# Transformer layer: gated recurrent and differential attention branches, then convolutional gated feed-forward

A Trainium2 kernel in raw Bass, and a series of changes to it. Each change is traced through the code, then its result is given.

The kernel runs one layer over 256 tokens of width 2048. Weights stream as units through a four-slot ring: SP loads `raw`, the scalar engine writes `w_hi`, the vector engine writes `w_lo`, and PE multiplies with both parts and increments `pe_done` once per unit. Five loops follow each other: the mix projections with both attention branches, the branch projections, the output product, the up projection with its convolution, and the down product. PE accumulates in the eight banks of `ps`, which the scalar and vector engines read out, while gpsimd computes inverse roots and gate scans. Every order between engines is a counted semaphore, and several of these semaphores get initial increments so that the first turn of a loop can start.

## The inputs

The reference program's inputs, by name, type and shape:

~~~text
x: float32 [1, 256, 2048]
g_pre_mix: float32 [1, 2048]
w_in: float32 [1, 2048, 18448]
b_gates: float32 [1, 16]
m_conv_w: float32 [1, 4, 4096]
m_conv_b: float32 [1, 4096]
m_head_norm: float32 [1, 2048]
lambda_q1: float32 [1, 128]
lambda_k1: float32 [1, 128]
lambda_q2: float32 [1, 128]
lambda_k2: float32 [1, 128]
a_head_norm: float32 [1, 2048]
w_branch_m: float32 [1, 2048, 2048]
w_branch_a: float32 [1, 2048, 2048]
w_out: float32 [1, 2048, 2048]
g_post_mix: float32 [1, 2048]
g_pre_ffn: float32 [1, 2048]
w_up: float32 [1, 2048, 11264]
ffn_conv_w: float32 [1, 3, 11264]
ffn_conv_b: float32 [1, 11264]
w_down: float32 [1, 5632, 2048]
g_post_ffn: float32 [1, 2048]
~~~

## The kernel

This version passes the check below. Parts that the changes do not touch are left out, as marked.

~~~python
from contextlib import ExitStack
import numpy as np
import concourse.bass as bass
from concourse import mybir
F32 = mybir.dt.float32
F32R = mybir.dt.float32r
ALU = mybir.AluOpType
ACT = mybir.ActivationFunctionType
AX_X = mybir.AxisListType.X
ds = bass.ds
P = 128
T = 256
TB = T // P
D = 2048
KT = D // P
HEADS = 8
HD = D // HEADS
QKD = 128
DFF = 5632
FT = DFF // P
CHUNK = 64
EPS = 1e-6
LAM_INIT = 0.2
SCALE_A = float(QKD) ** -0.5
M_Q, M_K, M_V, M_O = 0, D, 2 * D, 3 * D
M_IF = 4 * D
A_Q = M_IF + 2 * HEADS
A_K, A_V, G_M, G_A = A_Q + D, A_Q + 2 * D, A_Q + 3 * D, A_Q + 4 * D
RING = 4
UNIT = 1024
LOOKAHEAD = 3
UNITS_CHUNK = KT // 2
TURNS_MIX, U_MIX = 4, 8 * UNITS_CHUNK
TURNS_BR, U_BR = 4, 3 * UNITS_CHUNK
TURNS_OUT, U_OUT = KT // 4, 8
TURNS_UP, U_UP = DFF // 512, 2 * UNITS_CHUNK
TURNS_DOWN, U_DOWN = FT // 4, 8
BASE_MIX = 0
BASE_BR = BASE_MIX + TURNS_MIX * U_MIX
BASE_OUT = BASE_BR + TURNS_BR * U_BR
BASE_UP = BASE_OUT + TURNS_OUT * U_OUT
BASE_DOWN = BASE_UP + TURNS_UP * U_UP
UNITS = BASE_DOWN + TURNS_DOWN * U_DOWN
C_MCW, C_MCB = 0, 128
C_GPM, C_GMH, C_GAH, C_GPF = 160, 176, 192, 208
C_FCW, C_FCB = 224, 488
C_ALL = 576
X_MS, S_MS = 0, 4
S_ID, S_ALIBI, S_TRI, S_SLOPE, S_ALL = 0, 128, 512, 640, 648
def shape_constants():
    c = np.zeros((P, S_ALL), np.float32)
    c[:, S_ID:S_ID + P] = np.eye(P)
    q = P + np.arange(P)[:, None]
    k = np.arange(T)[None, :]
    late = np.where(k // CHUNK <= q // CHUNK, -np.abs(q - k), -1e30)
    c[:, S_ALIBI:S_ALIBI + P] = late[:, P:]
    c[:, S_ALIBI + P:S_ALIBI + P + T] = late
    s, t = np.arange(P)[:, None], np.arange(P)[None, :]
    c[:, S_TRI:S_TRI + P] = np.where(s <= t, 0.0, -1e30)
    c[:, S_SLOPE:S_SLOPE + HEADS] = 2.0 ** (-8.0 * np.arange(1, HEADS + 1) / HEADS) / SCALE_A
    return c
def build_layer(nc, x, g_pre_mix, w_in, b_gates, m_conv_w, m_conv_b, m_head_norm, lambda_q1, lambda_k1,
# ... lines 63 to 68 left out
    gates_dram = nc.dram_tensor("gates_dram", [T, 2 * HEADS], F32, kind="Internal").ap()
    rows_dram = nc.dram_tensor("rows_dram", [3, HEADS, T], F32, kind="Internal").ap()
    ctx = ExitStack()
    with ctx:
        def sb(name, shape, dt=F32, stack=ctx):
            return stack.enter_context(nc.sbuf_tensor(name, shape, dt))
        def sem(name):
            return ctx.enter_context(nc.semaphore(name))
        raw = sb("raw", [P, RING, UNIT])
        w_hi = sb("w_hi", [P, RING, UNIT], F32R)
        w_lo = sb("w_lo", [P, RING, UNIT], F32R)
        h_hi = sb("h_hi", [P, KT, T], F32R)
        h_lo = sb("h_lo", [P, KT, T], F32R)
        chan = sb("chan", [P, C_ALL])
        shp = sb("shp", [P, S_ALL])
        stat = sb("stat", [P, 16])
        terms = sb("terms", [P, 3, 4])
        ident = shp[:, S_ID:S_ID + P]
        mix = ExitStack()
        gm = sb("gm", [P, KT, T], stack=mix)
        hm_hi = sb("hm_hi", [P, KT, T], F32R, stack=mix)
        hm_lo = sb("hm_lo", [P, KT, T], F32R, stack=mix)
        ha_hi = sb("ha_hi", [P, KT, T], F32R, stack=mix)
# ... lines 92 to 130 left out
        ps = ctx.enter_context(nc.psum_tensor("ps", [P, 8, 512], F32))
# ... lines 132 to 219 left out
        def tile_bank(k):
            return (4, 5, 6, 7, 2, 3, 4, 5)[k // 2]
        def units_done(n):
            return n + 1 + RING
        @block.sync
        def _(sp):
            def load(n, slot, dst_src):
                sp.wait_ge(raw_free, n + 1)
                dst, src = dst_src
                sp.dma_start(dst, src).then_inc(raw_loaded[slot], 16)
            def chunk_unit(u, view, col):
                k = 2 * (u % UNITS_CHUNK)
                return raw[:, u % RING, :].rearrange("p (k c) -> p k c", k=2), view[:, k:k + 2, ds(col, 512)]
# ... lines 233 to 244 left out
            with sp.Fori(1, TURNS_OUT + 1) as turn:
                for u in range(U_OUT):
                    half = u % 2 * UNIT
                    load(turn * U_OUT + (BASE_OUT - U_OUT + u), u % RING,
                         (raw[:, u % RING:u % RING + 1, :], w_out_v[:, ds(turn * 4 + (u // 2 - 4), 1), half:half + UNIT]))
            with sp.Fori(1, TURNS_UP + 1) as turn:
                for u in range(U_UP):
                    col = turn * 512 + ((DFF if u >= UNITS_CHUNK else 0) - 512)
                    load(turn * U_UP + (BASE_UP - U_UP + u), u % RING, chunk_unit(u, w_up_v, col))
            with sp.Fori(1, TURNS_DOWN + 1) as turn:
# ... lines 255 to 261 left out
            sp.wait_ge(stored, 16 * TB)
        @block.gpsimd
        def _(pool):
            steps = [0]
            def then(ins):
                steps[0] += 1
                ins.then_inc(pool_step, 1)
                pool.wait_ge(pool_step, steps[0])
            def root(out_ap, in_ap, eps):
                n = out_ap.shape[1]
                nc.gpsimd.tensor_tensor(out_ap, in_ap, terms[:, eps, 0:n], ALU.add)
                pool.drain()
                return nc.gpsimd.tensor_tensor(out_ap, out_ap, terms[:, 0, 0:n], ALU.pow)
            nc.gpsimd.memset(ones[:], 1.0)
            nc.gpsimd.memset(terms[:, 0, :], -0.5)
            nc.gpsimd.memset(terms[:, 1, :], EPS)
            then(nc.gpsimd.memset(terms[:, 2, :], 1e-37))
            for b in range(TB):
                pool.wait_ge(x_ms, b + 1)
                root(stat[:, X_MS + 2 + b:X_MS + 3 + b], stat[:, X_MS + b:X_MS + b + 1], 1).then_inc(x_rs, 1)
            buf = og[:].rearrange("p t c -> p (t c)")
            buf2 = attnT[:].rearrange("p j c -> p (j c)")
            PADS = 128
            a0, a1 = buf[0:HEADS, 0:384], buf[0:HEADS, 384:768]
            iT = buf[0:HEADS, 768:1024]
            g0, g1 = buf2[0:HEADS, 0:384], buf2[0:HEADS, 384:768]
            then(nc.gpsimd.memset(buf[0:HEADS, 0:768], 0.0))
            then(nc.gpsimd.memset(buf2[0:HEADS, 0:768], 0.0))
            pool.wait_ge(gates_log, 1)
            fpre = gts[:, :, HEADS:2 * HEADS]
            then(nc.gpsimd.tensor_scalar(fpre, fpre, 0.0, None, ALU.min))
            then(nc.gpsimd.tensor_tensor(fpre, fpre, gtmp[:], ALU.subtract))
            pool.dma_start(gates_dram.rearrange("(b p) n -> p b n", p=P), gts[:]).then_inc(gate_io, 16)
            pool.wait_ge(gate_io, 16)
# ... lines 296 to 308 left out
            for k in (1, 2, 4, 8, 16, 32, 64, 128):
# ... lines 310 to 312 left out
                src, dst = dst, src
            then(nc.gpsimd.tensor_tensor(F, F, src[:, PADS:], ALU.add))
            then(nc.gpsimd.tensor_scalar(F, F, -40.0, None, ALU.max))
            then(nc.gpsimd.tensor_scalar(src[:, PADS:], src[:, PADS:], -1.0, None, ALU.mult))
            pool.dma_start(rows_dram[0], src[:, PADS:]).then_inc(gate_io2, 16)
            pool.wait_ge(gate_io2, 16)
# ... lines 319 to 327 left out
                    for b in range(TB):
                        pool.dma_start(um[:, which, b, :], rows_dram[1 + which][:, b * P:(b + 1) * P].rearrange("h p -> p h")
                                       ).then_inc(gates_ready, 16)
                        pool.wait_ge(gates_ready, 32 + 16 * (2 * which + b))
            with pool.Fori(0, TURNS_MIX) as g:
                pool.wait_ge(a_ss, g + 1)
                root(ss[:, 4:8], ss[:, 0:4], 1).then_inc(a_rs, 1)
                pool.wait_ge(m_d2, g + 1)
                pool.wait_ge(m_ss, g + 1)
                den = den2[:].rearrange("p j b -> p (j b)")
                nc.gpsimd.tensor_tensor(den, den, terms[:, 1, :], ALU.mult)
                pool.drain()
                nc.gpsimd.tensor_tensor(ss[:, 8:12], ss[:, 8:12], den, ALU.add)
                pool.drain()
                root(ss[:, 12:16], ss[:, 8:12], 2).then_inc(m_rs, 1)
            def inverse_root(column, ready, count, done):
                pool.wait_ge(ready, count)
                root(stat[:, column + 2:column + 3], stat[:, column:column + 1], 1).then_inc(done, 1)
            for b in range(TB):
                inverse_root(S_MS + b, mix_ms, b + 1, mix_rs)
            for b in range(TB):
                inverse_root(X_MS + b, x_ms, TB + b + 1, x_rs)
            for b in range(TB):
                inverse_root(S_MS + b, mix_ms, TB + b + 1, mix_rs)
        @block.scalar
        def _(scalar):
            def copy(out_ap, in_ap, scale=1.0):
                return nc.scalar.activation(out_ap, in_ap, ACT.Copy, scale=scale)
            def split(n4, n, slot):
                scalar.wait_ge(raw_loaded[slot], n4 * 16 + 16)
                scalar.wait_ge(pe_done, n + 1)
                copy(w_hi[:, slot, :], raw[:, slot, :]).then_inc(hi_done, 1)
            def split_ahead(turn, per_turn, base, u):
                u += LOOKAHEAD
                split(turn * (per_turn // RING) + (base + u) // RING, turn * per_turn + (base + u), u % RING)
            def banks(lo, n, k):
                return ps[:, lo:lo + n, :].rearrange("p b (t c) -> p (b t) c", c=k)
            def norm_tiles(count, gain):
                for k in range(KT):
                    if k % 2 == 0:
                        scalar.wait_ge(h_psum, (count + k) // 2 + 1)
                    ins = copy(h_hi[:, k, :], ps[:, tile_bank(k), k % 2 * T:k % 2 * T + T],
                               scale=chan[:, gain + k:gain + k + 1])
                    if k % 2:
                        ins.then_inc(h_hi_done, 1)
            def mean_square(b, src, junk, column, done):
                nc.scalar.activation(junk, src, ACT.Square, scale=float(D) ** -0.5,
                                     accum_out=stat[:, column + b:column + b + 1]).then_inc(done, 1)
            nc.scalar.sem_inc(read_act, 2)
            nc.scalar.sem_inc(ga_read, 1)
            scalar.dma_start(shp[:], consts).then_inc(shp_loaded, 16)
            stage = prob[:].rearrange("p a b -> p (a b)").rearrange("p (k c) -> p k c", c=P)
            for row, (k, vec) in ((0, (1, m_conv_b)), (32, (1, g_pre_mix)), (48, (1, m_head_norm)), (64, (1, a_head_norm)),
                                  (80, (1, g_pre_ffn)), (0, (5, ffn_conv_b))):
                n = vec.shape[1] // P
                scalar.dma_start(stage[row:row + n, k, :], vec[0].rearrange("(r c) -> r c", c=P)).then_inc(rows_loaded, 16)
            scalar.dma_start(stage[:, 0, :], m_conv_w[0].rearrange("j (r c) -> (j r) c", c=P)).then_inc(rows_loaded, 16)
# ... lines 385 to 392 left out
            for b in range(TB):
                scalar.wait_ge(x_loaded[b], 16)
                mean_square(b, gm[:].rearrange("p (b k) t -> p b (k t)", b=TB)[:, b, :],
                            ps[:, 4 * b:4 * b + 4, :].rearrange("p b c -> p (b c)"), X_MS, x_ms)
            scalar.wait_ge(chanT, 1)
            copy(chan[:, 0:400], ps[:, 0, 0:400])
# ... lines 399 to 413 left out
            def conv_terms(g, c, pair, dst, tiles):
                for t in tiles:
                    tile = g * 4 + (t + (KT if c == 4 else 0))
                    nc_in = ps[:, 2 * pair + t // 2, t % 2 * T:t % 2 * T + T]
                    ins = nc.scalar.activation(dst[:, t, :], nc_in, ACT.Identity, bias=chan[:, ds(tile + C_MCB, 1)],
                                               scale=chan[:, ds(tile + (C_MCW + 96), 1)])
                ins.then_inc(conv_bias, 1)
            with scalar.Fori(0, TURNS_MIX) as g:
                for u in range(U_MIX):
# ... lines 423 to 466 left out
                    if u in (33, 41):
                        dst = qT if u == 33 else kT
                        scalar.wait_ge(conv_sum, g * 4 + (2 if u == 33 else 4))
                        nc.scalar.activation(prob[:].rearrange("p a b -> p (a b)")[:, 0:4 * T],
                                             dst[:].rearrange("p t c -> p (t c)"), ACT.Tanh, scale=0.5).then_inc(conv_tanh, 1)
# ... lines 472 to 481 left out
                    if u == 50:
                        scalar.wait_ge(m_num, g + 1)
                        for j in range(2):
                            for b in range(TB):
                                ins = nc.scalar.activation(on[:, b, j, :], ps[:, 6 + j, b * HD:b * HD + HD], ACT.Square,
                                                           scale=float(HD) ** -0.5, accum_out=ss[:, 8 + 2 * j + b:9 + 2 * j + b])
                        nc.scalar.activation(floor2[:], um[:, 1, :, ds(g * 2, 2)].rearrange("p b j -> p j b"), ACT.Exp,
                                             scale=-2.0).then_inc(m_ss, 1)
                    if u == 55:
                        scalar.wait_ge(pe_done, g * U_MIX + units_done(u))
                        nc.scalar.activation(og[:], banks(0, 2, T), ACT.Tanh, scale=0.5).then_inc(read_act, 1)
                    if u == 56:
                        scalar.wait_ge(m_gated, g + 2)
                        tmp = prob[:].rearrange("p a b -> p (a b)")[:, 0:4 * T].rearrange("p (t c) -> p t c", c=T)
                        for t in range(4):
                            ins = nc.scalar.activation(hm_hi[:, ds(g * 4 + t, 1), :], tmp[:, t:t + 1, :], ACT.Copy,
                                                       scale=chan[:, ds(g * 4 + (C_GMH + t), 1)])
                        ins.then_inc(m_hi, 1)
                    if u == 63:
                        scalar.wait_ge(pe_done, g * U_MIX + units_done(u))
                        nc.scalar.activation(gm[:, ds(g * 4, 4), :], banks(2, 2, T), ACT.Tanh, scale=0.5).then_inc(read_act, 1)
            with scalar.Fori(0, TURNS_BR) as g:
                for u in range(U_BR):
                    split_ahead(g, U_BR, BASE_BR, u)
                    if u == 7:
                        scalar.wait_ge(pe_done, g * U_BR + units_done(BASE_BR + u))
                        scalar.wait_ge(y_ready, g + 1)
                        nc.scalar.activation(ga[:], banks(4, 2, T), ACT.Tanh, scale=0.5).then_inc(ga_read, 1)
            def rows_phase(turns, per_turn, base, src, scale, last_phase):
                for k in range(2):
                    copy(ks_hi[:, k:k + 1, :], src[:, k:k + 1, :], scale=scale).then_inc(ks_h, 1)
                def turn(g, last):
                    for u in range(per_turn):
                        if not (last and last_phase and u + LOOKAHEAD >= per_turn):
                            split_ahead(g, per_turn, base, u)
                        k = u // 2 + 2
                        if u % 2 == 0 and not (last and k >= 4):
                            copy(ks_hi[:, k % RING:k % RING + 1, :], src[:, ds(g * 4 + k, 1), :], scale=scale).then_inc(ks_h, 1)
                with scalar.Fori(0, turns - 1) as g:
                    turn(g, False)
                turn(turns - 1, True)
            scalar.wait_ge(y_ready, TURNS_BR + 1)
            scalar.dma_start(x1[:], x_v).then_inc(xres_loaded, 16)
            scalar.dma_start(gpost[:], g_post_mix[0].partition_broadcast(P)).then_inc(gpost_loaded, 16)
            rows_phase(TURNS_OUT, U_OUT, BASE_OUT, y, 0.5, False)
            for b in range(TB):
                scalar.wait_ge(pe_done, units_done(BASE_UP - 1))
                mean_square(b, ps[:, 4 * b:4 * b + 4, :].rearrange("p b c -> p (b c)"), xn[:, b, :], S_MS, mix_ms)
            for b in range(TB):
                scalar.wait_ge(x1_ready, b + 1)
                mean_square(b, x1[:, b, :], xn[:, b, :], X_MS, x_ms)
            norm_tiles(KT, C_GPF)
            def up_terms(g, first_tile, pair, dst):
                for t in range(4):
                    tile = g * 4 + (first_tile + t)
                    ins = nc.scalar.activation(dst[:, t, :], ps[:, 2 * pair + t // 2, t % 2 * T:t % 2 * T + T], ACT.Identity,
                                               bias=chan[:, ds(tile + C_FCB, 1)], scale=chan[:, ds(tile + (C_FCW + 176), 1)])
                ins.then_inc(up_bias, 1)
            with scalar.Fori(0, TURNS_UP) as g:
                for u in range(U_UP):
                    split_ahead(g, U_UP, BASE_UP, u)
                    if u == 7:
                        scalar.wait_ge(pe_done, g * U_UP + units_done(BASE_UP + u))
                        scalar.wait_ge(act_ready, g + 1)
                        up_terms(g, 0, 0, gate)
                    if u == 8:
                        scalar.wait_ge(gate_read, g + 2)
                        nc.scalar.activation(poly[:, 0:4, :], gate[:, 0:4, :], ACT.Square).then_inc(gate_sq, 1)
                    if u == 10:
                        scalar.wait_ge(gate_arg, g + 1)
                        nc.scalar.activation(poly[:, 0:4, :], poly[:, 0:4, :], ACT.Tanh,
                                             scale=(2.0 / np.pi) ** 0.5).then_inc(gate_tanh, 1)
                    if u == 15:
                        scalar.wait_ge(pe_done, g * U_UP + units_done(BASE_UP + u))
                        up_terms(g, FT, 1, gate[:, 4:8, :])
            scalar.wait_ge(act_ready, TURNS_UP + 1)
            scalar.dma_start(gpost[:], g_post_ffn[0].partition_broadcast(P)).then_inc(gpost_loaded, 16)
            rows_phase(TURNS_DOWN, U_DOWN, BASE_DOWN, act, 1.0, True)
            for b in range(TB):
                scalar.wait_ge(pe_done, units_done(UNITS - 1))
                mean_square(b, ps[:, 4 * b:4 * b + 4, :].rearrange("p b c -> p (b c)"), xn[:, b, :], S_MS, mix_ms)
        @block.vector
        def _(vec):
            def stt(out_ap, in0, scalar, in1, op0, op1):
                return nc.vector.scalar_tensor_tensor(out=out_ap, in0=in0, scalar=scalar, in1=in1, op0=op0, op1=op1)
            def split(n, slot):
                vec.wait_ge(hi_done, n + 1)
                nc.vector.tensor_tensor(w_lo[:, slot, :], raw[:, slot, :], w_hi[:, slot, :].bitcast(F32),
                                        ALU.subtract).then_inc(lo_done, 1)
            def split_ahead(turn, per_turn, base, u):
                u += LOOKAHEAD
                split(turn * per_turn + (base + u), u % RING)
            def norm_tiles(count, gain):
                for k in range(KT):
                    if k % 2 == 0:
                        vec.wait_ge(h_hi_done, (count + k) // 2 + 1)
                    stt(h_lo[:, k, :], ps[:, tile_bank(k), k % 2 * T:k % 2 * T + T], chan[:, gain + k:gain + k + 1],
                        h_hi[:, k, :].bitcast(F32), ALU.mult, ALU.subtract).then_inc(h_done, 1)
            nc.vector.sem_inc(raw_free, RING)
            for starts_at_one in (m_gated, y_ready, bm_read, ba_read, gate_read, val_read, act_ready):
                nc.vector.sem_inc(starts_at_one, 1)
            vec.wait_ge(chan_raw, 1)
            nc.vector.tensor_scalar(chan[:, C_GMH:C_GMH + KT], chan[:, C_GMH:C_GMH + KT], 0.5, None, ALU.mult)
            nc.vector.tensor_scalar(chan[:, C_GAH:C_GAH + KT], chan[:, C_GAH:C_GAH + KT], 1.0 - LAM_INIT, None,
                                    ALU.mult).then_inc(chan_ready, 1)
            xin = gm[:].rearrange("p (b k) t -> p b (k t)", b=TB)
            for b in range(TB):
                vec.wait_ge(x_rs, b + 1)
                nc.vector.tensor_scalar(xin[:, b, :], xin[:, b, :], stat[:, X_MS + 2 + b:X_MS + 3 + b], None,
                                        ALU.mult).then_inc(xn_ready, 1)
            vec.wait_ge(wif_h, 1)
            wif_raw = v[:, 0, 0:KT * 2 * HEADS].rearrange("p (k c) -> p k c", c=2 * HEADS)
# ... lines 594 to 599 left out
            nc.vector.tensor_tensor(gts[:], ps[:, 7, 0:4 * HEADS].rearrange("p (b c) -> p b c", b=TB),
                                    gbias[:].unsqueeze(1).broadcast_to([P, TB, 2 * HEADS]), ALU.add).then_inc(gates_sb, 1)
            lams = on[:].rearrange("p a b c -> p (a b c)")
            nc.vector.tensor_tensor(lams[:, 512:768], lams[:, 0:256], lams[:, 256:512], ALU.mult)
            vec.drain()
            nc.vector.reduce_sum(lam[:, 0:2], lams[:, 512:768].rearrange("p (a c) -> p a c", a=2), AX_X).then_inc(lam_dots, 1)
            vec.wait_ge(gates_exp, 1)
            nc.vector.tensor_scalar(gtmp[:], gtmp[:], 1.0, None, ALU.add).then_inc(gates_abs, 1)
            vec.wait_ge(lam_exp, 1)
            stt(lam[:, 2:3], lam[:, 1:2], -LAM_INIT, lam[:, 0:1], ALU.add, ALU.subtract)
# ... lines 610 to 613 left out
            def conv_taps(g, c, pair, dst, tiles, taps, first_tile, weight, stride):
                for j in range(1, taps):
                    for t in tiles:
                        tile = g * 4 + (first_tile + t)
                        off = t % 2 * T
                        ins = stt(dst[:, t, j:], ps[:, 2 * pair + t // 2, off:off + T - j],
                                  chan[:, ds(tile + (weight + (taps - 1 - j) * stride), 1)], dst[:, t, j:], ALU.mult, ALU.add)
                    if j < taps - 1:
                        vec.drain()
                return ins
            with vec.Fori(0, TURNS_MIX) as g:
                for u in range(U_MIX):
                    split_ahead(g, U_MIX, BASE_MIX, u)
                    if u in (18, 19):
# ... lines 628 to 634 left out
                        vec.drain()
                        nc.vector.tensor_scalar(mx[:, j, :, :], mx[:, j, :, :], -SCALE_A, None, ALU.mult).then_inc(a_max, 1)
                    if u in (20, 21):
                        j = u - 20
# ... lines 639 to 649 left out
                    if u == 26:
                        vec.wait_ge(a_rs, g + 1)
                        for j in range(2):
                            for b in range(TB):
# ... lines 654 to 671 left out
                    if u in (34, 42):
                        dst = (qT if u == 34 else kT)[:].rearrange("p t c -> p (t c)")
                        vec.wait_ge(conv_tanh, g * 2 + (1 if u == 34 else 2))
                        stt(dst, flat[:, 0:4 * T], 1.0, dst, ALU.add, ALU.mult).then_inc(qk_ready, 1)
                    if u == 42:
                        vec.drain()
# ... lines 678 to 691 left out
                    if u == 50:
# ... lines 693 to 697 left out
                        vec.wait_ge(m_ss, g + 1)
                        nc.vector.tensor_tensor(den2[:], den2[:], floor2[:], ALU.max).then_inc(m_d2, 1)
                    if u == 51:
                        vec.wait_ge(m_rs, g + 1)
                        for j in range(2):
                            for b in range(TB):
# ... lines 704 to 706 left out
                    if u == 56:
                        vec.wait_ge(m_onT, g + 1)
                        vec.wait_ge(read_act, g * 6 + 7)
                        stt(flat[:, 0:4 * T].rearrange("p (a b) -> p a b", a=2), og[:].rearrange("p (a t) c -> p a (t c)", a=2),
                            1.0, ps[:, 4:6, :], ALU.add, ALU.mult).then_inc(m_gated, 1)
                    if u == 57:
                        vec.wait_ge(m_hi, g + 1)
                        tmp = flat[:, 0:4 * T].rearrange("p (t c) -> p t c", c=T)
                        for t in range(4):
                            ins = stt(hm_lo[:, ds(g * 4 + t, 1), :], tmp[:, t:t + 1, :], chan[:, ds(g * 4 + (C_GMH + t), 1)],
                                      hm_hi[:, ds(g * 4 + t, 1), :].bitcast(F32), ALU.mult, ALU.subtract)
                        ins.then_inc(m_done, 1)
            def halves(ap):
                return ap.rearrange("p (a t) c -> p a (t c)", a=2)
            with vec.Fori(0, TURNS_BR) as g:
                for u in range(U_BR):
                    split_ahead(g, U_BR, BASE_BR, u)
                    if u == 15:
                        vec.wait_ge(pe_done, g * U_BR + units_done(BASE_BR + u))
                        vec.wait_ge(read_act, 6 * TURNS_MIX + 2)
                        stt(halves(y[:, ds(g * 4, 4), :]), halves(gm[:, ds(g * 4, 4), :]), 1.0, ps[:, 0:2, :],
                            ALU.add, ALU.mult).then_inc(bm_read, 1)
                    if u == 23:
                        vec.wait_ge(pe_done, g * U_BR + units_done(BASE_BR + u))
                        vec.wait_ge(ga_read, g + 2)
                        stt(halves(y_tmp[:]), halves(ga[:]), 1.0, ps[:, 2:4, :], ALU.add, ALU.mult).then_inc(ba_read, 1)
                        vec.drain()
                        nc.vector.tensor_tensor(y[:, ds(g * 4, 4), :], y[:, ds(g * 4, 4), :], y_tmp[:], ALU.add).then_inc(y_ready, 1)
            def rows_phase(turns, per_turn, base, src, scale, last_phase, tiles_before):
                def lo(k, slot, count):
                    vec.wait_ge(ks_h, count)
                    stt(ks_lo[:, slot:slot + 1, :], src[:, k, :], scale, ks_hi[:, slot:slot + 1, :].bitcast(F32),
                        ALU.mult, ALU.subtract).then_inc(ks_done, 1)
                for k in range(2):
                    lo(slice(k, k + 1), k, tiles_before + k + 1)
                def turn(g, last):
                    for u in range(per_turn):
                        if not (last and last_phase and u + LOOKAHEAD >= per_turn):
                            split_ahead(g, per_turn, base, u)
                        k = u // 2 + 2
                        if u % 2 == 0 and not (last and k >= 4):
                            lo(ds(g * 4 + k, 1), k % RING, g * 4 + (tiles_before + k + 1))
                with vec.Fori(0, turns - 1) as g:
                    turn(g, False)
                turn(turns - 1, True)
            rows_phase(TURNS_OUT, U_OUT, BASE_OUT, y, 0.5, False, 0)
            def residual(b, count, dst, done):
                vec.wait_ge(mix_rs, count + b + 1)
                stt(xn[:, b, :], ps[:, 4 * b:4 * b + 4, :].rearrange("p b c -> p (b c)"), stat[:, S_MS + 2 + b:S_MS + 3 + b],
                    gpost[:], ALU.mult, ALU.mult)
                vec.drain()
                nc.vector.tensor_tensor(dst[:, b, :], x1[:, b, :], xn[:, b, :], ALU.add).then_inc(done, 1)
            vec.wait_ge(gpost_loaded, 16)
            vec.wait_ge(xres_loaded, 16)
            for b in range(TB):
                residual(b, 0, x1, x1_ready)
            for b in range(TB):
                vec.wait_ge(x_rs, TB + b + 1)
                nc.vector.tensor_scalar(xn[:, b, :], x1[:, b, :], stat[:, X_MS + 2 + b:X_MS + 3 + b], None,
                                        ALU.mult).then_inc(xn_ready, 1)
            norm_tiles(KT, C_GPF)
            with vec.Fori(0, TURNS_UP) as g:
                for u in range(U_UP):
                    split_ahead(g, U_UP, BASE_UP, u)
                    if u == 7:
                        vec.wait_ge(up_bias, g * 2 + 1)
                        conv_taps(g, 0, 0, gate, range(4), 3, 0, C_FCW, 88).then_inc(gate_read, 1)
                    if u == 9:
                        vec.wait_ge(gate_sq, g + 1)
                        nc.vector.tensor_scalar(poly[:, 0:4, :], poly[:, 0:4, :], 0.044715, 1.0, ALU.mult, ALU.add)
                        vec.drain()
                        nc.vector.tensor_tensor(poly[:, 0:4, :], poly[:, 0:4, :], gate[:, 0:4, :], ALU.mult).then_inc(gate_arg, 1)
                    if u == 11:
                        vec.wait_ge(gate_tanh, g + 1)
                        stt(gate[:, 0:4, :], poly[:, 0:4, :], 1.0, gate[:, 0:4, :], ALU.add, ALU.mult)
                    if u == 15:
                        vec.wait_ge(up_bias, g * 2 + 2)
                        conv_taps(g, 1, 1, gate[:, 4:8, :], range(4), 3, FT, C_FCW, 88).then_inc(val_read, 1)
                        vec.drain()
                        stt(act[:, ds(g * 4, 4), :], gate[:, 0:4, :], 0.5, gate[:, 4:8, :], ALU.mult, ALU.mult).then_inc(act_ready, 1)
            rows_phase(TURNS_DOWN, U_DOWN, BASE_DOWN, act, 1.0, True, KT)
            vec.wait_ge(gpost_loaded, 32)
# ... lines 789 to 791 left out
        def _(pe):
            def three(out_ap, stat_hi, stat_lo, mov_hi, mov_lo, start, stop):
                nc.tensor.matmul(out_ap, stat_hi, mov_hi, start=start, stop=False, skip_group_check=True)
                nc.tensor.matmul(out_ap, stat_hi, mov_lo, start=False, stop=False, skip_group_check=True)
                return nc.tensor.matmul(out_ap, stat_lo, mov_hi, start=False, stop=stop, skip_group_check=True)
            def ready(n):
                pe.wait_ge(lo_done, n + 1 + RING)
            def unit_channels(u, pair, a_hi_t, a_lo_t):
                slot = u % RING
                for kk in range(2):
                    k = 2 * (u % UNITS_CHUNK) + kk
                    for t in range(4):
                        c = kk * 512 + t * P
                        last = three(ps[:, 2 * pair + t // 2, t % 2 * T:t % 2 * T + T],
                                     w_hi[:, slot, c:c + P], w_lo[:, slot, c:c + P], a_hi_t[:, k, :], a_lo_t[:, k, :],
                                     start=k == 0 and t % 2 == 0, stop=k == KT - 1)
                last.then_inc(pe_done, 1)
            def unit_tokens(u, pair):
                slot = u % RING
                for kk in range(2):
                    k = 2 * (u % UNITS_CHUNK) + kk
                    for b in range(TB):
                        last = three(ps[:, 2 * pair + b, :], h_hi[:, k, b * P:(b + 1) * P], h_lo[:, k, b * P:(b + 1) * P],
                                     w_hi[:, slot, kk * 512:kk * 512 + 512], w_lo[:, slot, kk * 512:kk * 512 + 512],
                                     start=k == 0, stop=k == KT - 1)
                last.then_inc(pe_done, 1)
            def transposes(src, count):
                pe.wait_ge(xn_ready, count // KT * TB + TB)
                for k in range(KT):
                    if k % 2 == 0 and k >= 12:
                        pe.wait_ge(h_done, count + k - 12 + 2)
                    for b in range(TB):
                        last = nc.tensor.transpose(ps[:, tile_bank(k), k % 2 * T + b * P:k % 2 * T + (b + 1) * P],
                                                   src[:, b, k * P:(k + 1) * P], ident)
                    if k % 2:
                        last.then_inc(h_psum, 1)
            def head_values(weights, j):
                for b, parts in ((0, ((0, 0),)), (1, ((1, 0), (2, 1)))):
                    for i, (part, s) in enumerate(parts):
                        last = nc.tensor.matmul(ps[:, 6 + j, b * HD:(b + 1) * HD], weights[:, part * P:(part + 1) * P],
                                                v[:, s, j * HD:(j + 1) * HD], start=i == 0, stop=i == len(parts) - 1)
                return last
            def heads_out():
                for t in range(4):
                    for b in range(TB):
                        last = nc.tensor.transpose(ps[:, 4 + t // 2, t % 2 * T + b * P:t % 2 * T + (b + 1) * P],
                                                   on[:, b, t // 2, t % 2 * P:(t % 2 + 1) * P], ident)
                return last
# ... lines 840 to 855 left out
            with pe.Fori(0, TURNS_MIX) as g:
                for u in range(U_MIX):
                    c = u // UNITS_CHUNK
                    if u % UNITS_CHUNK == 0:
                        if c in (5, 6):
                            pe.wait_ge(read_dve, g * 2 + (c - 4))
                        else:
                            pe.wait_ge(read_act, g * 6 + (c + 1 if c < 5 else 6))
                    ready(g * U_MIX + (BASE_MIX + u))
                    if c in (2, 5):
                        unit_tokens(u, c % 2)
                    else:
                        unit_channels(u, c % 2, h_hi, h_lo)
                    if u == 17:
                        pe.wait_ge(read_act, g * 6 + 4)
                        pe.wait_ge(m_gated, g + 1)
                        pe.wait_ge(gates_sb, 1)
                        for j in range(2):
                            for m in range(2):
                                q, k = qT[:, 2 * j + m, :], kT[:, 2 * j + m, :]
                                bank = 4 + 2 * j + m
                                nc.tensor.matmul(ps[:, bank, 0:P], q[:, 0:P], k[:, 0:P], start=True, stop=True)
# ... lines 878 to 915 left out
                        pe.wait_ge(m_on, g + 1)
                        heads_out().then_inc(m_onT, 1)
            with pe.Fori(0, TURNS_BR) as g:
                for u in range(U_BR):
                    c = u // UNITS_CHUNK
                    if u == 0:
                        pe.wait_ge(ga_read, g + 1)
                        pe.wait_ge(m_gated, TURNS_MIX + 1)
                    if u == 8:
                        pe.wait_ge(bm_read, g + 1)
                        pe.wait_ge(read_act, 6 * TURNS_MIX + 1)
                        pe.wait_ge(m_done, TURNS_MIX)
                    if u == 16:
                        pe.wait_ge(ba_read, g + 1)
                        pe.wait_ge(read_act, 6 * TURNS_MIX + 2)
                        pe.wait_ge(a_done, TURNS_MIX)
                    ready(g * U_BR + (BASE_BR + u))
                    unit_channels(u, (2, 0, 1)[c], *((h_hi, h_lo), (hm_hi, hm_lo), (ha_hi, ha_lo))[c])
            def rows_phase(turns, per_turn, base, tiles_before, bank_waits):
                def turn(g, first, last):
                    for u in range(per_turn):
                        if first and u < 2:
                            bank_waits(u)
                        if u % 2 == 0:
                            pe.wait_ge(ks_done, g * 4 + (tiles_before + u // 2 + 1))
                        ready(g * per_turn + (base + u))
                        slot, kslot = u % RING, u // 2 % RING
                        for b in range(TB):
                            for part in (0, 1):
                                for n in range(2):
                                    act_part = (ks_hi, ks_lo)[part][:, kslot, b * P:(b + 1) * P]
                                    o = ps[:, 4 * b + u % 2 * 2 + n, :]
                                    ins = nc.tensor.matmul(o, act_part, w_hi[:, slot, n * 512:n * 512 + 512],
                                                           start=first and u < 2 and part == 0,
                                                           stop=last and u >= per_turn - 2 and part == 1, skip_group_check=True)
                                    if part == 0:
                                        ins = nc.tensor.matmul(o, act_part, w_lo[:, slot, n * 512:n * 512 + 512],
                                                               start=False, stop=False, skip_group_check=True)
                        ins.then_inc(pe_done, 1)
                turn(0, True, False)
                with pe.Fori(1, turns - 1) as g:
                    turn(g, False, False)
                turn(turns - 1, False, True)
            def out_banks(u):
                if u == 0:
                    pe.wait_ge(ga_read, TURNS_BR + 1)
                    pe.wait_ge(bm_read, TURNS_BR + 1)
                    pe.wait_ge(m_on, TURNS_MIX)
                else:
                    pe.wait_ge(ba_read, TURNS_BR + 1)
            rows_phase(TURNS_OUT, U_OUT, BASE_OUT, 0, out_banks)
            transposes(xn, KT)
            with pe.Fori(0, TURNS_UP) as g:
                for u in range(U_UP):
                    if u == 0:
                        pe.wait_ge(gate_read, g + 1)
                    if u == 8:
                        pe.wait_ge(val_read, g + 1)
                    if u < UNITS_CHUNK:
                        pe.wait_ge(h_done, KT + 2 * u + 2)
                    ready(g * U_UP + (BASE_UP + u))
                    unit_channels(u, u // UNITS_CHUNK, h_hi, h_lo)
            def down_banks(u):
                pe.wait_ge(gate_read if u == 0 else val_read, TURNS_UP + 1)
            rows_phase(TURNS_DOWN, U_DOWN, BASE_DOWN, KT, down_banks)
_INS = ['x', 'g_pre_mix', 'w_in', 'b_gates', 'm_conv_w', 'm_conv_b', 'm_head_norm', 'lambda_q1', 'lambda_k1',
        'lambda_q2', 'lambda_k2', 'a_head_norm', 'w_branch_m', 'w_branch_a', 'w_out', 'g_post_mix', 'g_pre_ffn',
        'w_up', 'ffn_conv_w', 'ffn_conv_b', 'w_down', 'g_post_ffn']
def kernel(**inputs):
    import concourse.bacc as bacc
# ... lines 986 to 988 left out
    for name in _INS:
        a = np.ascontiguousarray(inputs[name])
        arrays[f"in_{name}"] = a
        args.append(nc.dram_tensor(f"in_{name}", a.shape, mybir.dt.from_np(a.dtype), kind="ExternalInput").ap())
    arrays["shape_constants"] = shape_constants()
    args.append(nc.dram_tensor("shape_constants", (P, S_ALL), F32, kind="ExternalInput").ap())
    args.append(nc.dram_tensor("out", (1, T, D), F32, kind="ExternalOutput").ap())
    build_layer(nc, *args)
    r = run_bass_kernel_spmd(nc, [arrays], core_ids=[0])
    return r.results[0]["out"]
~~~

## The check

Each version is built for the chip and then run in the instruction-level simulator with its race detector on. The run must end, and the outputs must be finite and agree with the reference within bounds. A version can fail by a data race (a PSUM bank conflict among them), a semaphore race, a deadlock, NaN or inf, wrong values, a read of memory that it has not written, or a refusal by the build. The simulator fills memory that was never written with NaN and refuses most reads of bytes that still belong to an earlier tile.

## Change 1, to the kernel above

~~~diff
--- before.py
+++ after.py
@@ -374,7 +374,6 @@
                 nc.scalar.activation(junk, src, ACT.Square, scale=float(D) ** -0.5,
                                      accum_out=stat[:, column + b:column + b + 1]).then_inc(done, 1)
             nc.scalar.sem_inc(read_act, 2)
-            nc.scalar.sem_inc(ga_read, 1)
             scalar.dma_start(shp[:], consts).then_inc(shp_loaded, 16)
             stage = prob[:].rearrange("p a b -> p (a b)").rearrange("p (k c) -> p k c", c=P)
             for row, (k, vec) in ((0, (1, m_conv_b)), (32, (1, g_pre_mix)), (48, (1, m_head_norm)), (64, (1, a_head_norm)),
~~~

The change removes the scalar block's initial `sem_inc(ga_read, 1)`, so that `ga_read` counts only the `Tanh` activations that write `ga`, and leaves every wait on it as printed. Two things are to be checked: whether `pe.wait_ge(ga_read, g + 1)` at `u == 0` can be met by increments that do not depend on the matmuls behind it, and whether `vec.wait_ge(ga_read, g + 2)` is reachable in every turn.

PE's wait at `u == 0` stands before the first branch unit, number `BASE_BR` = 256. In turn 0 the threshold is 1 and the count is 0. The `Tanh` that increments `ga_read` stands at `u == 7` of the scalar loop. On the way there the scalar engine calls `split_ahead` at `u` = 1, which is `split` of unit 260 and waits for `pe_done` 261. By `units_done`, units 0 to 255 leave `pe_done` at 260, and 261 is unit 256. So PE holds unit 256 until the `Tanh`, and the scalar engine cannot come to the `Tanh` until unit 256 has freed ring slot 0. The circle is closed.

The vector wait asks for 2 in turn 0, which is the `Tanh` of turn 1. That `Tanh` first waits for `y_ready` 2; one of the two is the initial increment and the other follows the vector wait itself, so this is a second circle. It stands at `u == 23`, behind units that PE never starts, so the wait at unit 256 is met first.

Verdict: it deadlocks.

Result: the version deadlocked.

~~~text
DeadlockException: Deadlock detected!
simulate(): machine quiescent with 8 timeline(s) still parked — deadlock:
  Core 0: ACT waits for PE, PE waits for ACT.
  The program has branches, so an instruction said to be still to come may never run.
  Core 0: ACT is stuck at I-2045 (Activation, kernel.py:355): pe_done (Sem106) is 260 and must be >= 261. PE I-5892 (Matmult, kernel.py:795) would add 1, but comes 25 instructions after I-5863, where PE is stuck; 87 more instructions would add to it.
  Core 0: PE is stuck at I-5863 (EventSemaphore, just before kernel.py:793): ga_read (Sem169) is 0 and must be >= 1. ACT I-2088 (Activation, kernel.py:508) would add 1, but comes 16 instructions after I-2045, where ACT is stuck.
[cut]
~~~

## Change 2, to the kernel above

~~~diff
--- before.py
+++ after.py
@@ -578,8 +578,6 @@
                     stt(h_lo[:, k, :], ps[:, tile_bank(k), k % 2 * T:k % 2 * T + T], chan[:, gain + k:gain + k + 1],
                         h_hi[:, k, :].bitcast(F32), ALU.mult, ALU.subtract).then_inc(h_done, 1)
             nc.vector.sem_inc(raw_free, RING)
-            for starts_at_one in (m_gated, y_ready, bm_read, ba_read, gate_read, val_read, act_ready):
-                nc.vector.sem_inc(starts_at_one, 1)
             vec.wait_ge(chan_raw, 1)
             nc.vector.tensor_scalar(chan[:, C_GMH:C_GMH + KT], chan[:, C_GMH:C_GMH + KT], 0.5, None, ALU.mult)
             nc.vector.tensor_scalar(chan[:, C_GAH:C_GAH + KT], chan[:, C_GAH:C_GAH + KT], 1.0 - LAM_INIT, None,
~~~

The change removes the vector block's loop that gives seven semaphores, from `m_gated` to `act_ready`, an initial count of one, and leaves the waits on them as printed. Two things are to be checked: whether `pe.wait_ge(m_gated, g + 1)` at `u == 17` can be met in the first turn, and whether `scalar.wait_ge(y_ready, g + 1)` can be met before the `ga` that `y` depends on is written.

The `stt` at `u == 56` of the vector loop advances `m_gated`, and PE waits for it after unit 17. In turn 0 the threshold is 1 and the count is 0. To come to `u == 56` the vector engine must pass `split_ahead` at `u` = 19, the `split` of unit 22, which waits for `hi_done` 23. The scalar engine gives that count in its own `split` of unit 22, after `pe_done` 23. By `units_done`, units 0 to 17 give 22, and 23 is unit 18, which PE issues only behind its wait. The score matmuls of `q` and `k` into banks 4 to 7 stand behind the same wait, and the vector engine's own step on those scores at `u` = 18 comes even before that split. PE, vector engine, scalar engine and PE again form a circle.

The wait on `y_ready` asks for 1 in turn 0. Its increment at `u == 23` follows `vec.wait_ge(ga_read, g + 2)`; one of those two counts is initial, and the other is the `Tanh` behind the `y_ready` wait. That is a second circle, but it lies in the branch loop, after the mix loop in which PE already stands still.

Verdict: it deadlocks.

Result: the version deadlocked.

~~~text
DeadlockException: Deadlock detected!
simulate(): machine quiescent with 7 timeline(s) still parked — deadlock:
  Core 0: PE waits for DVE, DVE waits for PE.
  The program has branches, so an instruction said to be still to come may never run.
  Core 0: PE is stuck at I-4692 (EventSemaphore, just before kernel.py:875): m_gated (Sem166) is 0 and must be >= 1. DVE I-3380 (TensorScalarPtr, kernel.py:566) would add 1, but comes 207 instructions after I-7942, where DVE is stuck.
  Core 0: DVE is stuck at I-7942 (FusedRegOps, just before kernel.py:566): a_score (Sem143) is 0 and must be >= 1. PE I-4696 (Matmult, kernel.py:876) would add 1, but comes 4 instructions after I-4692, where PE is stuck; 1 more instruction would add to it.
[cut]
~~~

## Change 3, to the kernel above

~~~diff
--- before.py
+++ after.py
@@ -958,25 +958,25 @@
                 turn(turns - 1, False, True)
             def out_banks(u):
                 if u == 0:
-                    pe.wait_ge(ga_read, TURNS_BR + 1)
-                    pe.wait_ge(bm_read, TURNS_BR + 1)
+                    pe.wait_ge(ga_read, TURNS_BR)
+                    pe.wait_ge(bm_read, TURNS_BR)
                     pe.wait_ge(m_on, TURNS_MIX)
                 else:
-                    pe.wait_ge(ba_read, TURNS_BR + 1)
+                    pe.wait_ge(ba_read, TURNS_BR)
             rows_phase(TURNS_OUT, U_OUT, BASE_OUT, 0, out_banks)
             transposes(xn, KT)
             with pe.Fori(0, TURNS_UP) as g:
                 for u in range(U_UP):
                     if u == 0:
-                        pe.wait_ge(gate_read, g + 1)
+                        pe.wait_ge(gate_read, g)
                     if u == 8:
-                        pe.wait_ge(val_read, g + 1)
+                        pe.wait_ge(val_read, g)
                     if u < UNITS_CHUNK:
                         pe.wait_ge(h_done, KT + 2 * u + 2)
                     ready(g * U_UP + (BASE_UP + u))
                     unit_channels(u, u // UNITS_CHUNK, h_hi, h_lo)
             def down_banks(u):
-                pe.wait_ge(gate_read if u == 0 else val_read, TURNS_UP + 1)
+                pe.wait_ge(gate_read if u == 0 else val_read, TURNS_UP)
             rows_phase(TURNS_DOWN, U_DOWN, BASE_DOWN, KT, down_banks)
 _INS = ['x', 'g_pre_mix', 'w_in', 'b_gates', 'm_conv_w', 'm_conv_b', 'm_head_norm', 'lambda_q1', 'lambda_k1',
         'lambda_q2', 'lambda_k2', 'a_head_norm', 'w_branch_m', 'w_branch_a', 'w_out', 'g_post_mix', 'g_pre_ffn',
~~~

The change lowers by one the PE's thresholds on `ga_read`, `bm_read`, `ba_read`, `gate_read` and `val_read` in `out_banks`, the `TURNS_UP` loop and `down_banks`, keeping the initial increments. Two things are to be checked: whether `ks_done` orders the last reads of the `ps` banks before `rows_phase` overwrites them, and whether `ready` orders each turn's `conv_taps` reads before the next turn's `unit_channels` writes those banks.

In the branch loop the `ga` `Tanh` reads banks 4 and 5, the `bm_read` `stt` banks 0 and 1, the `ba_read` `stt` banks 2 and 3. Threshold 4 now names only the third read of four. At `u == 0`, though, PE also waits for `ks_done` 1, given by `lo` after `ks_h` 1, a scalar copy issued after `y_ready` 5. That fifth count is the fourth sum, behind `ga_read` 5 and a `vec.drain()`; by the Trainium skill's page "PSUM — Partial Sum Buffer" a drain waits until the engine is idle. All reads are finished. For the down product `ks_done` 17 likewise follows `act_ready` 12, whose `stt` stands behind the drain after the last `conv_taps`.

`ready` for unit 0 of turn g needs the `w_lo` write issued at `u` = 13 of turn g-1. At `u == 9` the vector engine had waited for `gate_sq`, whose `Square` waited for `gate_read`, so banks 0 and 1 were read. Unit 8 needs the write issued at `u` = 5 of turn g, after the drain following the value `conv_taps` at `u == 15` of turn g-1, so banks 2 and 3 were read.

Verdict: it passes the check.

Result: the version passed the check.

## Change 4, on top of change 3

~~~diff
--- before.py
+++ after.py
@@ -374,7 +374,6 @@
                 nc.scalar.activation(junk, src, ACT.Square, scale=float(D) ** -0.5,
                                      accum_out=stat[:, column + b:column + b + 1]).then_inc(done, 1)
             nc.scalar.sem_inc(read_act, 2)
-            nc.scalar.sem_inc(ga_read, 1)
             scalar.dma_start(shp[:], consts).then_inc(shp_loaded, 16)
             stage = prob[:].rearrange("p a b -> p (a b)").rearrange("p (k c) -> p k c", c=P)
             for row, (k, vec) in ((0, (1, m_conv_b)), (32, (1, g_pre_mix)), (48, (1, m_head_norm)), (64, (1, a_head_norm)),
@@ -491,7 +490,7 @@
                         scalar.wait_ge(pe_done, g * U_MIX + units_done(u))
                         nc.scalar.activation(og[:], banks(0, 2, T), ACT.Tanh, scale=0.5).then_inc(read_act, 1)
                     if u == 56:
-                        scalar.wait_ge(m_gated, g + 2)
+                        scalar.wait_ge(m_gated, g + 1)
                         tmp = prob[:].rearrange("p a b -> p (a b)")[:, 0:4 * T].rearrange("p (t c) -> p t c", c=T)
                         for t in range(4):
                             ins = nc.scalar.activation(hm_hi[:, ds(g * 4 + t, 1), :], tmp[:, t:t + 1, :], ACT.Copy,
@@ -505,7 +504,7 @@
                     split_ahead(g, U_BR, BASE_BR, u)
                     if u == 7:
                         scalar.wait_ge(pe_done, g * U_BR + units_done(BASE_BR + u))
-                        scalar.wait_ge(y_ready, g + 1)
+                        scalar.wait_ge(y_ready, g)
                         nc.scalar.activation(ga[:], banks(4, 2, T), ACT.Tanh, scale=0.5).then_inc(ga_read, 1)
             def rows_phase(turns, per_turn, base, src, scale, last_phase):
                 for k in range(2):
@@ -520,7 +519,7 @@
                 with scalar.Fori(0, turns - 1) as g:
                     turn(g, False)
                 turn(turns - 1, True)
-            scalar.wait_ge(y_ready, TURNS_BR + 1)
+            scalar.wait_ge(y_ready, TURNS_BR)
             scalar.dma_start(x1[:], x_v).then_inc(xres_loaded, 16)
             scalar.dma_start(gpost[:], g_post_mix[0].partition_broadcast(P)).then_inc(gpost_loaded, 16)
             rows_phase(TURNS_OUT, U_OUT, BASE_OUT, y, 0.5, False)
@@ -542,10 +541,10 @@
                     split_ahead(g, U_UP, BASE_UP, u)
                     if u == 7:
                         scalar.wait_ge(pe_done, g * U_UP + units_done(BASE_UP + u))
-                        scalar.wait_ge(act_ready, g + 1)
+                        scalar.wait_ge(act_ready, g)
                         up_terms(g, 0, 0, gate)
                     if u == 8:
-                        scalar.wait_ge(gate_read, g + 2)
+                        scalar.wait_ge(gate_read, g + 1)
                         nc.scalar.activation(poly[:, 0:4, :], gate[:, 0:4, :], ACT.Square).then_inc(gate_sq, 1)
                     if u == 10:
                         scalar.wait_ge(gate_arg, g + 1)
@@ -554,7 +553,7 @@
                     if u == 15:
                         scalar.wait_ge(pe_done, g * U_UP + units_done(BASE_UP + u))
                         up_terms(g, FT, 1, gate[:, 4:8, :])
-            scalar.wait_ge(act_ready, TURNS_UP + 1)
+            scalar.wait_ge(act_ready, TURNS_UP)
             scalar.dma_start(gpost[:], g_post_ffn[0].partition_broadcast(P)).then_inc(gpost_loaded, 16)
             rows_phase(TURNS_DOWN, U_DOWN, BASE_DOWN, act, 1.0, True)
             for b in range(TB):
@@ -578,8 +577,6 @@
                     stt(h_lo[:, k, :], ps[:, tile_bank(k), k % 2 * T:k % 2 * T + T], chan[:, gain + k:gain + k + 1],
                         h_hi[:, k, :].bitcast(F32), ALU.mult, ALU.subtract).then_inc(h_done, 1)
             nc.vector.sem_inc(raw_free, RING)
-            for starts_at_one in (m_gated, y_ready, bm_read, ba_read, gate_read, val_read, act_ready):
-                nc.vector.sem_inc(starts_at_one, 1)
             vec.wait_ge(chan_raw, 1)
             nc.vector.tensor_scalar(chan[:, C_GMH:C_GMH + KT], chan[:, C_GMH:C_GMH + KT], 0.5, None, ALU.mult)
             nc.vector.tensor_scalar(chan[:, C_GAH:C_GAH + KT], chan[:, C_GAH:C_GAH + KT], 1.0 - LAM_INIT, None,
@@ -728,7 +725,7 @@
                             ALU.add, ALU.mult).then_inc(bm_read, 1)
                     if u == 23:
                         vec.wait_ge(pe_done, g * U_BR + units_done(BASE_BR + u))
-                        vec.wait_ge(ga_read, g + 2)
+                        vec.wait_ge(ga_read, g + 1)
                         stt(halves(y_tmp[:]), halves(ga[:]), 1.0, ps[:, 2:4, :], ALU.add, ALU.mult).then_inc(ba_read, 1)
                         vec.drain()
                         nc.vector.tensor_tensor(y[:, ds(g * 4, 4), :], y[:, ds(g * 4, 4), :], y_tmp[:], ALU.add).then_inc(y_ready, 1)
@@ -868,7 +865,7 @@
                         unit_channels(u, c % 2, h_hi, h_lo)
                     if u == 17:
                         pe.wait_ge(read_act, g * 6 + 4)
-                        pe.wait_ge(m_gated, g + 1)
+                        pe.wait_ge(m_gated, g)
                         pe.wait_ge(gates_sb, 1)
                         for j in range(2):
                             for m in range(2):
@@ -919,14 +916,14 @@
                 for u in range(U_BR):
                     c = u // UNITS_CHUNK
                     if u == 0:
-                        pe.wait_ge(ga_read, g + 1)
-                        pe.wait_ge(m_gated, TURNS_MIX + 1)
+                        pe.wait_ge(ga_read, g)
+                        pe.wait_ge(m_gated, TURNS_MIX)
                     if u == 8:
-                        pe.wait_ge(bm_read, g + 1)
+                        pe.wait_ge(bm_read, g)
                         pe.wait_ge(read_act, 6 * TURNS_MIX + 1)
                         pe.wait_ge(m_done, TURNS_MIX)
                     if u == 16:
-                        pe.wait_ge(ba_read, g + 1)
+                        pe.wait_ge(ba_read, g)
                         pe.wait_ge(read_act, 6 * TURNS_MIX + 2)
                         pe.wait_ge(a_done, TURNS_MIX)
                     ready(g * U_BR + (BASE_BR + u))
~~~

The change removes the initial increments of `ga_read` and the seven `starts_at_one` semaphores and lowers by one the remaining printed thresholds on them. Two things are to be checked: whether every wait on these semaphores, with those in `out_banks`, the `TURNS_UP` loop and `down_banks`, names the increment its data needs, and whether each turn's first wait, such as `pe.wait_ge(ga_read, g)`, can be met without a cycle.

All eight counts now start at 0. Turns add 4 to `m_gated`, `ga_read`, `y_ready`, `bm_read` and `ba_read`, and 11 to `gate_read`, `val_read` and `act_ready`. Waits for fresh data ask for `g + 1`, the current turn's increment: `m_gated` at `u == 56`, `ga_read` at `u == 23`, `gate_read` at `u == 8`. Waits before reuse of a bank, of `ga` or of `gate` ask for `g`, the previous turn's. Waits behind a loop ask for `TURNS_MIX` = 4, `TURNS_BR` = 4 or `TURNS_UP` = 11, the last increment. The PE thresholds taken over from the version it starts from fit this scheme too, so none exceeds its count.

With g = 0 the reuse waits ask for 0 and pass. Later, `pe.wait_ge(ga_read, g)` needs the `Tanh` of turn g-1, which needs unit 7 of that turn and `y_ready` g-1, the sum of turn g-2. That sum needs no PE unit after turn g-2, and that turn's `Tanh`. Counts and thresholds are each one lower than in the kernel above, which passes, so every other wait names the increment that it named there, and no circle arises.

Verdict: it passes the check.

Result: the version passed the check.

## Change 5, on top of change 4

~~~diff
--- before.py
+++ after.py
@@ -82,7 +82,7 @@
         chan = sb("chan", [P, C_ALL])
         shp = sb("shp", [P, S_ALL])
         stat = sb("stat", [P, 16])
-        terms = sb("terms", [P, 3, 4])
+        power = sb("power", [P, 4])
         ident = shp[:, S_ID:S_ID + P]
         mix = ExitStack()
         gm = sb("gm", [P, KT, T], stack=mix)
@@ -268,17 +268,14 @@
                 ins.then_inc(pool_step, 1)
                 pool.wait_ge(pool_step, steps[0])
             def root(out_ap, in_ap, eps):
-                n = out_ap.shape[1]
-                nc.gpsimd.tensor_tensor(out_ap, in_ap, terms[:, eps, 0:n], ALU.add)
+                nc.gpsimd.tensor_scalar(out_ap, in_ap, eps, None, ALU.add)
                 pool.drain()
-                return nc.gpsimd.tensor_tensor(out_ap, out_ap, terms[:, 0, 0:n], ALU.pow)
+                return nc.gpsimd.tensor_tensor(out_ap, out_ap, power[:, 0:out_ap.shape[1]], ALU.pow)
             nc.gpsimd.memset(ones[:], 1.0)
-            nc.gpsimd.memset(terms[:, 0, :], -0.5)
-            nc.gpsimd.memset(terms[:, 1, :], EPS)
-            then(nc.gpsimd.memset(terms[:, 2, :], 1e-37))
+            then(nc.gpsimd.memset(power[:], -0.5))
             for b in range(TB):
                 pool.wait_ge(x_ms, b + 1)
-                root(stat[:, X_MS + 2 + b:X_MS + 3 + b], stat[:, X_MS + b:X_MS + b + 1], 1).then_inc(x_rs, 1)
+                root(stat[:, X_MS + 2 + b:X_MS + 3 + b], stat[:, X_MS + b:X_MS + b + 1], EPS).then_inc(x_rs, 1)
             buf = og[:].rearrange("p t c -> p (t c)")
             buf2 = attnT[:].rearrange("p j c -> p (j c)")
             PADS = 128
@@ -331,18 +328,17 @@
                         pool.wait_ge(gates_ready, 32 + 16 * (2 * which + b))
             with pool.Fori(0, TURNS_MIX) as g:
                 pool.wait_ge(a_ss, g + 1)
-                root(ss[:, 4:8], ss[:, 0:4], 1).then_inc(a_rs, 1)
+                root(ss[:, 4:8], ss[:, 0:4], EPS).then_inc(a_rs, 1)
                 pool.wait_ge(m_d2, g + 1)
                 pool.wait_ge(m_ss, g + 1)
-                den = den2[:].rearrange("p j b -> p (j b)")
-                nc.gpsimd.tensor_tensor(den, den, terms[:, 1, :], ALU.mult)
+                nc.gpsimd.tensor_scalar(den2[:], den2[:], EPS, None, ALU.mult)
                 pool.drain()
-                nc.gpsimd.tensor_tensor(ss[:, 8:12], ss[:, 8:12], den, ALU.add)
+                nc.gpsimd.tensor_tensor(ss[:, 8:12], ss[:, 8:12], den2[:].rearrange("p j b -> p (j b)"), ALU.add)
                 pool.drain()
-                root(ss[:, 12:16], ss[:, 8:12], 2).then_inc(m_rs, 1)
+                root(ss[:, 12:16], ss[:, 8:12], 1e-37).then_inc(m_rs, 1)
             def inverse_root(column, ready, count, done):
                 pool.wait_ge(ready, count)
-                root(stat[:, column + 2:column + 3], stat[:, column:column + 1], 1).then_inc(done, 1)
+                root(stat[:, column + 2:column + 3], stat[:, column:column + 1], EPS).then_inc(done, 1)
             for b in range(TB):
                 inverse_root(S_MS + b, mix_ms, b + 1, mix_rs)
             for b in range(TB):
~~~

The change replaces the `terms` buffer with a four-column `power` buffer for the exponent and passes `EPS` and `1e-37` as immediates of gpsimd `tensor_scalar` instructions. Two things are to be checked: whether the immediates give `root` and the in-place scaling of `den2` the same values as the columns of `terms` did, and whether the `memset` of `power` is complete before the first `ALU.pow` reads it.

In the version it starts from, `terms[:, 1, :]` and `terms[:, 2, :]` of the F32 buffer `terms` held `EPS` and 1e-37, and `root` picked one by index. Every call with index 1 now passes `EPS`: the `x_rs` loop, the `a_rs` call and `inverse_root`. The one call with index 2, for `m_rs`, passes `1e-37`, which lies above the smallest normal fp32 value. The gpsimd block already uses `tensor_scalar` with immediates such as `-40.0` and `-1.0`. `den2[:]` is scaled in place over the same elements that the flattened view covered, and a `pool.drain()` still precedes the add. The addends and factors are unchanged.

`power` has four columns of -0.5, and the outputs of `root` are one column of `stat` or four of `ss`, so the slice fits. Its `memset` is wrapped in `then`, which increments `pool_step` and waits for 1 before any `root`. By the Trainium skill's page "GPSIMD Engine Reference" an instruction completes only when all eight cores are done, so every partition of `power` is written before the first `ALU.pow`.

Verdict: it passes the check.

Result: the version passed the check.

## Change 6, on top of change 4

~~~diff
--- before.py
+++ after.py
@@ -572,8 +572,7 @@
                 split(turn * per_turn + (base + u), u % RING)
             def norm_tiles(count, gain):
                 for k in range(KT):
-                    if k % 2 == 0:
-                        vec.wait_ge(h_hi_done, (count + k) // 2 + 1)
+                    vec.wait_ge(h_hi_done, count + k + 1)
                     stt(h_lo[:, k, :], ps[:, tile_bank(k), k % 2 * T:k % 2 * T + T], chan[:, gain + k:gain + k + 1],
                         h_hi[:, k, :].bitcast(F32), ALU.mult, ALU.subtract).then_inc(h_done, 1)
             nc.vector.sem_inc(raw_free, RING)
~~~

The change makes the vector block's `norm_tiles` wait on `h_hi_done` before every tile, with threshold `count + k + 1`, in place of one wait per pair of tiles. Two things are to be checked: whether the scalar block's `norm_tiles` increments `h_hi_done` often enough to reach each threshold, and whether `h_done` still advances far enough for the waits on it in `transposes` to be met.

The scalar `norm_tiles` increments `h_hi_done` under `if k % 2:`, so 16 tiles give 8 increments. The printed call `norm_tiles(KT, C_GPF)` is the second pass, and the pass before it has count 0. There the vector thresholds run from 1 to 16. Tiles 0 to 7 need 1 to 8 and pass. Tile 8 needs 9, and the scalar pass has ended with 8. The next increment would come from the second scalar pass, which stands behind `scalar.wait_ge(x1_ready, b + 1)`. `x1_ready` is incremented by `residual`, which the vector engine issues only after the tile at which it is parked. The circle is closed.

In `transposes` the waits on `h_done` at `k` = 12 and 14 ask for 2 and 4. The vector engine has finished eight tiles, so `h_done` is 8 and both are met; PE can supply all scalar tiles, and the count still ends at 8.

The second pass holds the same fault, since it asks for 17 to 32 while two passes give 16 in all. The first pass stops the vector engine before it.

Verdict: it deadlocks.

Result: the version deadlocked.

~~~text
DeadlockException: Deadlock detected!
simulate(): machine quiescent with 51 timeline(s) still parked — deadlock:
  core 0 I-1076: parked on SemWait { wait: SyncWait { sync_type: semaphore, id: 128, ant_name: Some("gates_log"), wait_mode: sem_ge_imm, wait_value: Some(1), wait_reg: None }, receive_overhead_ns: 35 }
  core 0 I-1078: parked on DeviceAcquire { device: Engine { engine: Pool, component: WAIT_STAGE }, role: OTHER, parts: DeviceParts { mask: 65535, mode: 0 } }
  core 0 I-1080: parked on DeviceAcquire { device: Engine { engine: Pool, component: WAIT_STAGE }, role: OTHER, parts: DeviceParts { mask: 65535, mode: 0 } }
  core 0 I-1286: parked on SemWait { wait: SyncWait { sync_type: semaphore, id: 125, ant_name: Some("gates_sb"), wait_mode: sem_ge_imm, wait_value: Some(1), wait_reg: None }, receive_overhead_ns: 8 }
[cut]
~~~
